# A change to a kernel

A Trainium2 kernel in Tile. Each change is traced through the code before it is run; then its result is given, and at the end why.

## The inputs

From the reference program:

~~~python
D_MODEL = 1024
BATCH = 1
SEQ = 512
DEPTH = 1
LRU_WIDTH = 1024
LRU_BLOCKS = 16
LRU_BLOCK_W = LRU_WIDTH // LRU_BLOCKS
CONV_WIDTH = 4
LRU_C = 8.0
HEAD_DIM = 64
N_Q_HEADS = 16
N_KV_HEADS = 4
Q_PER_KV = N_Q_HEADS // N_KV_HEADS
ATTN_WIDTH = N_Q_HEADS * HEAD_DIM
KV_WIDTH = N_KV_HEADS * HEAD_DIM
WINDOW = 128
BLOCK = 128
ROPE_THETA = 10000.0
D_FF = 2816
MACARON_SCALE = 0.5
NORM_EPS = 1e-6
MASK_VALUE = -1e30
IN_WIDTH = 2 * LRU_WIDTH + ATTN_WIDTH + 2 * KV_WIDTH + 2 * D_MODEL
IN_SPLITS = (
    LRU_WIDTH,
    2 * LRU_WIDTH,
    2 * LRU_WIDTH + ATTN_WIDTH,
    2 * LRU_WIDTH + ATTN_WIDTH + KV_WIDTH,
    2 * LRU_WIDTH + ATTN_WIDTH + 2 * KV_WIDTH,
    2 * LRU_WIDTH + ATTN_WIDTH + 2 * KV_WIDTH + D_MODEL,
)
kernel_name = "hybrid_rglru_swa_sink_macaron_block"
_drawn_inputs = setup_inputs
def setup_inputs(seed: int = 0) -> dict:
    key = jax.random.key(seed)
    ks = jax.random.split(key, 24)
    def nrm(k, shape, scale):
        return jax.random.normal(k, shape, jnp.float32) * scale
    def gain(k, shape):
        return 1.0 + 0.05 * jax.random.normal(k, shape, jnp.float32)
    u = jax.random.uniform(ks[13], (DEPTH, LRU_WIDTH), jnp.float32, minval=0.9, maxval=0.999)
    a0 = u ** (1.0 / LRU_C)
    lam = jnp.log(a0) - jnp.log1p(-a0)
    return {
        "x": nrm(ks[0], (BATCH, SEQ, D_MODEL), 1.0),
        "ffn1_pre_g": gain(ks[1], (DEPTH, D_MODEL)),
        "ffn1_w_gu": nrm(ks[2], (DEPTH, D_MODEL, 2 * D_FF), D_MODEL ** -0.5),
        "ffn1_w_down": nrm(ks[3], (DEPTH, D_FF, D_MODEL), D_FF ** -0.5),
        "ffn1_post_g": gain(ks[4], (DEPTH, D_MODEL)),
        "mix_pre_g": gain(ks[5], (DEPTH, D_MODEL)),
        "w_in": nrm(ks[6], (DEPTH, D_MODEL, IN_WIDTH), D_MODEL ** -0.5),
        "conv_w": nrm(ks[7], (DEPTH, CONV_WIDTH, LRU_WIDTH), CONV_WIDTH ** -0.5),
        "conv_b": nrm(ks[8], (DEPTH, LRU_WIDTH), 0.01),
        "lru_w_a": nrm(ks[9], (DEPTH, LRU_BLOCKS, LRU_BLOCK_W, LRU_BLOCK_W), LRU_BLOCK_W ** -0.5),
        "lru_b_a": nrm(ks[10], (DEPTH, LRU_WIDTH), 0.01),
        "lru_w_x": nrm(ks[11], (DEPTH, LRU_BLOCKS, LRU_BLOCK_W, LRU_BLOCK_W), LRU_BLOCK_W ** -0.5),
        "lru_b_x": nrm(ks[12], (DEPTH, LRU_WIDTH), 0.01),
        "lru_lambda": lam,
        "attn_sinks": nrm(ks[14], (DEPTH, N_Q_HEADS), 0.5),
        "w_proj_lru": nrm(ks[15], (DEPTH, LRU_WIDTH, D_MODEL), LRU_WIDTH ** -0.5),
        "w_proj_attn": nrm(ks[16], (DEPTH, ATTN_WIDTH, D_MODEL), ATTN_WIDTH ** -0.5),
        "w_out": nrm(ks[17], (DEPTH, D_MODEL, D_MODEL), D_MODEL ** -0.5),
        "mix_post_g": gain(ks[18], (DEPTH, D_MODEL)),
        "ffn2_pre_g": gain(ks[19], (DEPTH, D_MODEL)),
        "ffn2_w_gu": nrm(ks[20], (DEPTH, D_MODEL, 2 * D_FF), D_MODEL ** -0.5),
        "ffn2_w_down": nrm(ks[21], (DEPTH, D_FF, D_MODEL), D_FF ** -0.5),
        "ffn2_post_g": gain(ks[22], (DEPTH, D_MODEL)),
    }
def setup_inputs(seed=0):
    import zlib
    import numpy as np
    out = dict(_drawn_inputs(seed))
    spreads = {}
    factors = {'lru_b_a': 32.715, 'lru_b_x': 22.541, 'attn_sinks': 4.726, 'ffn2_post_g': 3.575}
    for name, (base, spread) in spreads.items():
        noise = np.random.default_rng([zlib.crc32(name.encode()), seed]).standard_normal(out[name].shape)
        drawn = base * np.exp(spread * noise) if base else spread * noise
        out[name] = __import__('jax').numpy.asarray(drawn.astype(out[name].dtype))
    for name, factor in factors.items():
        out[name] = (out[name] * factor).astype(out[name].dtype)
    return out
~~~

## The kernel

This version passes the check below.

~~~python
from contextlib import ExitStack
import concourse.bass as bass
import concourse.tile as tile
from concourse import mybir
from concourse.masks import make_identity
from concourse._compat import with_exitstack
F32 = mybir.dt.float32
F32R = mybir.dt.float32r
AF = mybir.ActivationFunctionType
ALU = mybir.AluOpType
AX = mybir.AxisListType
PSUM = bass.MemoryType.PSUM
DRAM = bass.MemoryType.DRAM
P = 128
Y0, Y1 = 2, 2
W0, W1 = 3, 2
TA = (6, 6, 5)
TF = {"b1": (3, 3, 3, 3), "b2": (3, 3, 3, 4)}
AT0, AT1 = (2, 3, 4, 5, 6, 7), (0, 1)
T = 512
NT = T // P
D = 1024
KD = D // P
FF = 2816
KF = FF // P
EPS = 1e-6
NH = 16
NKV = 4
HD = 64
SQRT_2_PI = 0.7978845608028654
GELU_C = 0.044715
@with_exitstack
def hybrid_block_kernel(ctx, tc, x, gains, gu1, dn1, w_x, w_gate, w_qkv, w_gl, w_ga, w_pl, w_pa,
                        w_o, gu2, dn2, vecs, bd, sinks, rope, mask, out):
    nc = tc.nc
    V, A, G, PE, SP = nc.vector, nc.scalar, nc.gpsimd, nc.tensor, nc.sync
    const = ctx.enter_context(tc.tile_pool(name="const", bufs=1))
    upool = ctx.enter_context(tc.tile_pool(name="upool", bufs=1))
    big = ctx.enter_context(tc.tile_pool(name="big", bufs=15))
    rawp = ctx.enter_context(tc.tile_pool(name="rawp", bufs=3))
    t4p = ctx.enter_context(tc.tile_pool(name="t4p", bufs=5))
    t2p = ctx.enter_context(tc.tile_pool(name="t2p", bufs=10))
    small = ctx.enter_context(tc.tile_pool(name="small", bufs=8))
    psum = ctx.enter_context(tc.tile_pool(name="psum", bufs=8, space=PSUM))
    dram = ctx.enter_context(tc.tile_pool(name="dram", bufs=1, space=DRAM))
    def bank(name):
        return psum.tile([P, 512], F32, name=name, tag="bank")
    def t4(name, dtype=F32):
        return t4p.tile([P, 1024], dtype, name=name, tag="t4")
    def t2(name, dtype=F32):
        return t2p.tile([P, 512], dtype, name=name, tag="t2")
    def b8(name, shape, dtype=F32):
        return big.tile(shape, dtype, name=name, tag="b8")
    def sm(name, n=1):
        return small.tile([P, n], F32, name=name, tag=f"sm{n}")
    worder = []
    for gu, dn in ((gu1, dn1), (gu2, dn2)):
        worder += [gu[j, i] for j in range(KF) for i in range(2)]
        worder += [dn[c] for c in range(KF)]
        if gu is gu1:
            worder += [w_x[c] for c in range(4)] + [w_qkv[0, i] for i in range(4)]
            worder += [w_x[c] for c in range(4, 8)] + [w_qkv[1, i] for i in range(4)]
            worder += [w_gate[c] for c in range(8)] + [w_qkv[2, i] for i in range(4)]
            worder += [w[c] for c in range(8) for w in (w_gl, w_pl)]
            worder += [w[c] for c in range(8) for w in (w_ga, w_pa)]
            worder += [w_o[c] for c in range(8)]
    AHEAD = 2
    RAHEAD = 3
    raws = []
    wready = []
    wdma = []
    wpos = [0]
    def wload(upto):
        while len(raws) < min(upto, len(worder)):
            n = len(raws)
            raw = rawp.tile([P, 1024], F32, name=f"wraw{n}", tag="wraw")
            wdma.append(SP.dma_start(raw, worder[n]))
            raws.append(raw)
    def wsplit(upto):
        while len(wready) < min(upto, len(worder)):
            n = len(wready)
            w = b8(f"w{n}", [P, 2, 1024], F32R)
            A.copy(w[:, 0, :], raws[n])
            V.tensor_tensor(out=w[:, 1, :], in0=raws[n], in1=w[:, 0, :].bitcast(F32),
                                               op=ALU.subtract)
            wready.append((w[:, 0, :], w[:, 1, :]))
            wload(n + 1 + RAHEAD)
    def wget():
        i = wpos[0]
        wpos[0] += 1
        wsplit(i + 1 + AHEAD)
        return wready[i]
    live = []
    def start(gen):
        n = next(gen, None)
        if n is not None:
            live.append([gen, n])
    def tick():
        for item in list(live):
            item[1] -= 1
            if item[1] <= 0:
                n = next(item[0], None)
                if n is None:
                    live.remove(item)
                else:
                    item[1] = n
    def mm3(o, ah, al, bh, bl, start, stop):
        PE.matmul(o, lhsT=ah, rhs=bh, start=start, stop=False)
        PE.matmul(o, lhsT=ah, rhs=bl, start=False, stop=False)
        PE.matmul(o, lhsT=al, rhs=bh, start=False, stop=stop)
    def gain_pair(i, n, name):
        t = b8(name, [P, 2, D])
        for j in range(n):
            (SP if name == "g_pre1" else A).dma_start(t[:, j, :], gains[i + j].partition_broadcast(P))
        return t[:, 0, :], t[:, 1, :]
    xv = x.rearrange("(t p) d -> t p d", p=P)
    ov = out.rearrange("(t p) d -> t p d", p=P)
    xin = []
    for t in range(NT):
        xt = b8(f"x_{t}", [P, 2, D])
        SP.dma_start(xt[:, 0, :], xv[t])
        xin.append(xt)
        if t == 0:
            g_pre = gain_pair(0, 1, "g_pre1")[0]
        if t >= 1:
            wload(t)
    ident = const.tile([P, P], F32, name="ident")
    make_identity(nc, ident)
    mhalf = const.tile([P, 1], F32, name="mhalf")
    G.memset(mhalf, -0.5)
    def rstd(ms, name):
        r = sm(name)
        G.tensor_tensor(out=r, in0=ms, in1=mhalf, op=ALU.pow)
        return r
    def new_u(name):
        uh = upool.tile([P, KD, T], F32R, name=f"{name}h", tag="uh")
        ul = upool.tile([P, KD, T], F32R, name=f"{name}l", tag="ul")
        return uh, ul
    def normalise(h, un, t, g, name):
        ms = sm(f"{name}ms{t}")
        A.activation(un, h, AF.Square, scale=1.0 / 32.0, accum_out=ms)
        me = sm(f"{name}me{t}")
        V.tensor_scalar_add(me, ms, EPS)
        r = rstd(me, f"{name}r{t}")
        V.scalar_tensor_tensor(out=un, in0=h, scalar=r, in1=g, op0=ALU.mult, op1=ALU.mult)
        return un
    def to_features(un, t, u, name):
        uh, ul = u
        for half in range(2):
            b = bank(f"{name}tp{t}{half}")
            for i in range(4):
                k = 4 * half + i
                PE.transpose(out=b[:, i * P:(i + 1) * P], in_=un[:, k * P:(k + 1) * P], identity=ident)
            bv = b.rearrange("p (k t) -> p k t", k=4)
            sl = (slice(None), slice(4 * half, 4 * half + 4), slice(t * P, (t + 1) * P))
            A.copy(uh[sl], bv)
            V.tensor_tensor(out=ul[sl], in0=bv, in1=uh[sl].bitcast(F32), op=ALU.subtract)
    def post_norm(banks, t, g, rh, scale, name, dst=None):
        ms2 = sm(f"{name}ps{t}", 2)
        res, h = rh[:, 0, :], rh[:, 1, :]
        junk = t4(f"{name}sq{t}")
        cols = (slice(0, 512), slice(512, 1024))
        for i in range(2):
            A.activation(junk[:, cols[i]], banks[i], AF.Square, scale=1.0 / 32.0, accum_out=ms2[:, i:i + 1])
            V.scalar_tensor_tensor(out=h[:, cols[i]], in0=banks[i], scalar=scale, in1=g[:, cols[i]],
                                   op0=ALU.mult, op1=ALU.mult)
        me = sm(f"{name}pe{t}")
        V.tensor_scalar(out=me, in0=ms2[:, 0:1], scalar1=ms2[:, 1:2], scalar2=EPS, op0=ALU.add, op1=ALU.add)
        r = rstd(me, f"{name}pr{t}")
        if dst is None:
            V.scalar_tensor_tensor(out=h, in0=h, scalar=r, in1=res, op0=ALU.mult, op1=ALU.add)
            return h
        for i in range(2):
            V.scalar_tensor_tensor(out=h[:, cols[i]], in0=h[:, cols[i]], scalar=r, in1=res[:, cols[i]],
                                   op0=ALU.mult, op1=ALU.add)
            (SP if i == 0 else A).dma_start(dst[:, cols[i]], h[:, cols[i]])
    def feat_chunk(b, w, u, tok):
        wh, wl = w
        for k in range(KD):
            ks = slice(k * P, (k + 1) * P)
            mm3(b[:, tok], wh[:, ks], wl[:, ks], u[0][:, k, tok], u[1][:, k, tok], k == 0, k == KD - 1)
    ALL = slice(0, T)
    HALVES = (slice(0, T // 2), slice(T // 2, T))
    def first_four(u, name, done):
        first = []
        for i in range(4):
            first.append((wget(), bank(f"{name}{i}")))
        for tok in HALVES:
            for i, (w, b) in enumerate(first):
                feat_chunk(b, w, u, tok)
                tick()
                if tok is HALVES[1]:
                    done(i, b)
    def split_chunk(p, ph, pl, i):
        A.copy(ph[:, i, :], p[:, i, :])
        V.tensor_tensor(out=pl[:, i, :], in0=p[:, i, :], in1=ph[:, i, :].bitcast(F32), op=ALU.subtract)
    def gate_up(u, name):
        ps = []
        sp = []
        def split(c):
            if c % 4 == 0:
                sp.append((b8(f"{name}ph{c // 4}", [P, 4, T], F32R), b8(f"{name}pl{c // 4}", [P, 4, T], F32R)))
            split_chunk(ps[c // 4], *sp[-1], c % 4)
        def chunk(c):
            if c + 2 < KF and c >= 2:
                split(c + 2)
            return sp[c // 4]
        def tail(j, bg, bu):
            if j % 4 == 0:
                ps.append(b8(f"{name}p{j // 4}", [P, 4, T]))
            s = t2(f"{name}s{j}")
            A.activation(s, bg, AF.Tanh, scale=0.5)
            V.scalar_tensor_tensor(out=s, in0=s, scalar=1.0, in1=bg, op0=ALU.add, op1=ALU.mult)
            V.scalar_tensor_tensor(out=ps[-1][:, j % 4, :], in0=s, scalar=0.5, in1=bu, op0=ALU.mult, op1=ALU.mult)
        bs = []
        def done(i, b):
            bs.append(b)
            if i % 2 == 1:
                tail(i // 2, bs[i - 1], b)
        first_four(u, f"{name}f", done)
        for j in range(2, KF):
            bb = []
            for i in range(2):
                w = wget()
                b = bank(f"{name}g{j}{i}")
                feat_chunk(b, w, u, ALL)
                tick()
                bb.append(b)
            tail(j, *bb)
            if j >= KF - 4:
                split(j - KF + 4)
        return chunk
    def token_out(chunk, n, epilogue, name, TAIL):
        banks = {}
        def block(t, c, w, half):
            ph, pl = chunks[c]
            ts_ = slice(t * P, (t + 1) * P)
            if (t, half) not in banks:
                banks[t, half] = bank(f"{name}o{t}{half}")
            ns = slice(half * 512, (half + 1) * 512)
            mm3(banks[t, half], ph[:, c % 4, ts_], pl[:, c % 4, ts_], w[0][:, ns], w[1][:, ns], c == 0, c == n - 1)
        chunks = {}
        tail = []
        for c in range(n):
            w = wget()
            chunks[c] = chunk(c)
            if c < n - TAIL:
                for t in range(NT):
                    for half in range(2):
                        block(t, c, w, half)
                tick()
            else:
                tail.append((c, w))
        for t in range(NT):
            for half in range(2):
                for c, w in tail:
                    block(t, c, w, half)
            start(epilogue(t, (banks[t, 0], banks[t, 1])))
            tick()
    def boundary(src, dst, g_post, g_pre, u, scale, name):
        rhs = []
        def residual():
            t = len(rhs)
            if t < NT:
                rh = b8(f"{name}rh{t}", [P, 2, D])
                A.dma_start(rh[:, 0, :], src[t])
                rhs.append(rh)
        residual()
        residual()
        def epilogue(t, banks):
            residual()
            h = post_norm(banks, t, g_post, rhs[t], scale, f"{name}q", dst[t] if g_pre is None else None)
            if g_pre is None:
                return
            un = normalise(h, t4(f"{name}un{t}"), t, g_pre, f"{name}n")
            A.dma_start(dst[t], h)
            yield TF[name][t]
            to_features(un, t, u, f"{name}n")
        return epilogue
    u1 = new_u("u1")
    def first_norm(t):
        un = normalise(xin[t][:, 0, :], xin[t][:, 1, :], t, g_pre, "n1")
        if t >= 2:
            yield t - 1
        to_features(un, t, u1, "n1")
    for t in range(NT):
        start(first_norm(t))
        if t < 2:
            wsplit(t + 1)
    chunk1 = gate_up(u1, "f1")
    g_post, g_pre = gain_pair(1, 2, "g_b1")
    u2 = new_u("u2")
    hs = [dram.tile([P, D], F32, name=f"h_spill{t}") for t in range(NT)]
    token_out(chunk1, KF, boundary(xv, hs, g_post, g_pre, u2, 0.5, "b1"), "f1", TA[0])
    vec = const.tile([P, 8, KD], F32, name="vec")
    sink = const.tile([P, NH], F32, name="sink")
    cs = const.tile([P, 2, NT, HD // 2], F32, name="cs")
    msk = const.tile([P, 2 * P], F32, name="msk")
    with tc.issue_after(wdma[2 * KF].ins):
        SP.dma_start(vec, vecs)
        SP.dma_start(sink, sinks.partition_broadcast(P))
        SP.dma_start(cs, rope)
        SP.dma_start(msk, mask)
    hb = const.tile([P, 2, KD], F32, name="hb")
    V.tensor_scalar_mul(hb, vec[:, 5:7, :], 0.5)
    lam = vec[:, 7, :]
    sp = const.tile([P, KD], F32, name="sp")
    z = const.tile([P, KD], F32, name="z")
    q2 = const.tile([P, KD], F32, name="q2")
    A.activation(z, lam, AF.Abs)
    A.activation(z, z, AF.Exp, scale=-1.0)
    V.tensor_scalar_add(q2, z, 2.0)
    V.reciprocal(q2, q2)
    V.tensor_tensor(out=z, in0=z, in1=q2, op=ALU.mult)
    V.tensor_tensor(out=q2, in0=z, in1=z, op=ALU.mult)
    V.tensor_scalar_mul(sp, q2, 1.0 / 17.0)
    for d in range(15, 1, -2):
        V.scalar_tensor_tensor(out=sp, in0=sp, scalar=1.0 / d, in1=q2, op0=ALU.add, op1=ALU.mult)
    V.scalar_tensor_tensor(out=sp, in0=sp, scalar=1.0, in1=z, op0=ALU.add, op1=ALU.mult)
    V.tensor_scalar(out=z, in0=lam, scalar1=-1.0, scalar2=0.0, op0=ALU.mult, op1=ALU.max)
    V.scalar_tensor_tensor(out=sp, in0=sp, scalar=2.0, in1=z, op0=ALU.mult, op1=ALU.add)
    nsp = const.tile([P, KD], F32, name="nsp")
    V.tensor_scalar_mul(nsp, sp, -4.0)
    bdt = []
    for i in range(2):
        raw = t4(f"bdraw{i}")
        A.dma_start(raw, bd[i])
        t = b8(f"bd{i}", [P, 2, D], F32R)
        A.copy(t[:, 0, :], raw)
        V.tensor_tensor(out=t[:, 1, :], in0=raw, in1=t[:, 0, :].bitcast(F32), op=ALU.subtract)
        bdt.append(t)
    def lru_chunk(c, b, a4, m4, bx4, last):
        i = c % 4
        xc = t2(f"xc{c}")
        A.activation(xc, b, AF.Identity, scale=vec[:, 3, c:c + 1], bias=vec[:, 4, c:c + 1])
        for s in range(1, 4):
            V.scalar_tensor_tensor(out=xc[:, s:], in0=b[:, :T - s], scalar=vec[:, 3 - s, c:c + 1], in1=xc[:, s:],
                                   op0=ALU.mult, op1=ALU.add)
        xh, xl = t2(f"xch{c}", F32R), t2(f"xcl{c}", F32R)
        A.copy(xh, xc)
        V.tensor_tensor(out=xl, in0=xc, in1=xh.bitcast(F32), op=ALU.subtract)
        yield Y1 if c >= 4 else Y0
        cb = slice(c * P, (c + 1) * P)
        br, bi = bank(f"r{c}"), bank(f"i{c}")
        mm3(br, bdt[0][:, 0, cb], bdt[0][:, 1, cb], xh, xl, True, True)
        mm3(bi, bdt[1][:, 0, cb], bdt[1][:, 1, cb], xh, xl, True, True)
        tr = t2(f"tr{c}")
        A.activation(tr, br, AF.Tanh, scale=0.5, bias=hb[:, 0, c:c + 1])
        ti = bx4[:, i, :]
        A.activation(ti, bi, AF.Tanh, scale=0.5, bias=hb[:, 1, c:c + 1])
        V.scalar_tensor_tensor(out=ti, in0=ti, scalar=1.0, in1=xc, op0=ALU.add, op1=ALU.mult)
        A.activation(a4[:, i, :], tr, AF.Exp, scale=nsp[:, c:c + 1], bias=nsp[:, c:c + 1])
        A.activation(tr, tr, AF.Tanh, scale=nsp[:, c:c + 1], bias=nsp[:, c:c + 1])
        A.activation(m4[:, i, :], a4[:, i, :], AF.Square)
        V.scalar_tensor_tensor(out=m4[:, i, :], in0=m4[:, i, :], scalar=1.0, in1=tr, op0=ALU.add, op1=ALU.mult)
        if not last:
            return
        yield 1
        V.tensor_scalar_min(m4, m4, 0.0)
        A.activation(m4, m4, AF.Sqrt, scale=-0.25)
        for i in range(4):
            yield 1
            V.tensor_tensor(out=bx4[:, i, :], in0=bx4[:, i, :], in1=m4[:, i, :], op=ALU.mult)
            V.tensor_tensor_scan(out=m4[:, i, :], data0=a4[:, i, :], data1=bx4[:, i, :], initial=0.0,
                                 op0=ALU.mult, op1=ALU.add)
    hl = []
    def x_group(gi):
        a4, m4, bx4 = (b8(f"{n}{gi}", [P, 4, T]) for n in ("la", "lm", "lb"))
        hl.append(m4)
        cr = range(4 * gi, 4 * gi + 4)
        if gi == 0:
            first_four(u2, "x", lambda c, b: start(lru_chunk(c, b, a4, m4, bx4, c == cr[-1])))
        else:
            for c in cr:
                w = wget()
                b = bank(f"x{c}")
                feat_chunk(b, w, u2, ALL)
                tick()
                start(lru_chunk(c, b, a4, m4, bx4, c == cr[-1]))
    def qkv_group(gi, unit=lambda i: None):
        bs = [bank(f"qkv{gi}_{t}") for t in range(NT)]
        for kk in range(4):
            wh, wl = wget()
            for t in range(NT):
                for k2 in range(2):
                    k = 2 * kk + k2
                    ns = slice(k2 * 512, (k2 + 1) * 512)
                    ts_ = slice(t * P, (t + 1) * P)
                    mm3(bs[t], u2[0][:, k, ts_], u2[1][:, k, ts_], wh[:, ns], wl[:, ns], k == 0, k == KD - 1)
            tick()
            unit(kk)
        return bs
    def rotate(b, n, t, name):
        zv = b[:, :n * HD].rearrange("p (h e) -> p h e", e=HD // 2)
        sh = [P, 2 * n, HD // 2]
        za, zb = t2(f"{name}a"), t2(f"{name}b")
        av = za[:, :n * HD].rearrange("p (h e) -> p h e", e=HD // 2)
        bv = zb[:, :n * HD].rearrange("p (h e) -> p h e", e=HD // 2)
        V.tensor_tensor(out=av, in0=zv, in1=cs[:, 0, t:t + 1, :].broadcast_to(sh), op=ALU.mult)
        V.tensor_tensor(out=bv, in0=zv, in1=cs[:, 1, t:t + 1, :].broadcast_to(sh), op=ALU.mult)
        a5 = av.rearrange("p (h two) e -> p h two e", two=2)
        b5 = bv.rearrange("p (h two) e -> p h two e", two=2)
        G.tensor_tensor(out=a5[:, :, 0, :], in0=a5[:, :, 0, :], in1=b5[:, :, 1, :], op=ALU.subtract)
        G.tensor_tensor(out=a5[:, :, 1, :], in0=a5[:, :, 1, :], in1=b5[:, :, 0, :], op=ALU.add)
        return za[:, :n * HD].rearrange("p (h e) -> p h e", e=HD)
    def kv_tile(b, t, kp, vt):
        ko = rotate(b, NKV, t, f"ko{t}")
        ks = t4(f"ks{t}", F32R).rearrange("p (s g u e) -> p s g u e", s=2, g=NKV, u=2)
        kb = ko.rearrange("p g (u e) -> p g u e", u=1).broadcast_to([P, NKV, 2, HD])
        A.copy(ks[:, 0], kb)
        V.tensor_tensor(out=ks[:, 1], in0=kb, in1=ks[:, 0].bitcast(F32), op=ALU.subtract)
        vv = b[:, NKV * HD:].rearrange("p (g e) -> p g e", e=HD)
        A.copy(vt[:, t, :, 0, :], vv)
        V.tensor_tensor(out=vt[:, t, :, 1, :], in0=vv, in1=vt[:, t, :, 0, :].bitcast(F32), op=ALU.subtract)
        yield 1 + t
        for s in range(2):
            b = bank(f"kt{t}{s}")
            for g in range(NKV):
                PE.transpose(out=b[:, g * P:(g + 1) * P],
                             in_=ks[:, s, g].rearrange("p u e -> p (u e)").bitcast(F32), identity=ident)
            for i in range(2):
                bv = b[:, 2 * i * P:(2 * i + 2) * P].rearrange("p (g k) -> p g k", g=2)
                if s == 0:
                    A.copy(kp[i][:, s, t], bv)
                else:
                    V.tensor_copy(kp[i][:, s, t], bv)
    def q_tile(b, t, gi, qt):
        qo = rotate(b, 8, t, f"qo{gi}{t}")
        qs = t4(f"qs{gi}{t}", F32R).rearrange("p (h s e) -> p h s e", h=8, s=2)
        A.copy(qs[:, :, 0, :], qo)
        V.tensor_tensor(out=qs[:, :, 1, :], in0=qo, in1=qs[:, :, 0, :].bitcast(F32), op=ALU.subtract)
        yield 1 + t
        for half in range(2):
            b = bank(f"qtp{gi}{t}{half}")
            for i in range(4):
                PE.transpose(out=b[:, i * P:(i + 1) * P],
                             in_=qs[:, 4 * half + i].rearrange("p s e -> p (s e)").bitcast(F32), identity=ident)
            bv = b.rearrange("p (h k) -> p h k", h=4)
            dst = qt[t // 2][:, t % 2, 4 * half:4 * half + 4, :]
            if half == 0:
                A.copy(dst, bv)
            else:
                V.tensor_copy(dst, bv)
    def attend(g, n, qt, kp, vt, y):
        nm = f"at{g}{n}"
        nk = 1 if n == 0 else 2
        W = nk * P
        tiles = slice(n - nk + 1, n + 1)
        s = t4(f"{nm}s")[:, :4 * W].rearrange("p (h w) -> p h w", h=4)
        mk = msk[:, 2 * P - W:].rearrange("p (o w) -> p o w", o=1).broadcast_to([P, 2, W])
        for half in range(2):
            b = bank(f"{nm}b{half}")
            for i in range(2):
                q = qt[n // 2][:, n % 2, (g % 2) * 4 + 2 * half + i, :]
                o = b[:, i * W:(i + 1) * W].rearrange("p (a k) -> p a k", a=nk)
                for sgn in range(2):
                    PE.matmul(o, lhsT=q, rhs=kp[g // 2][:, sgn, tiles, g % 2, :], start=sgn == 0, stop=sgn == 1)
            V.scalar_tensor_tensor(out=s[:, 2 * half:2 * half + 2, :],
                                   in0=b[:, :2 * W].rearrange("p (h w) -> p h w", h=2), scalar=HD ** -0.5, in1=mk,
                                   op0=ALU.mult, op1=ALU.add)
        sk = sink[:, 4 * g:4 * g + 4]
        mx = sm(f"{nm}m", 4)
        V.reduce_max(mx, s, axis=AX.X)
        V.tensor_tensor(out=mx, in0=mx, in1=sk, op=ALU.max)
        es = sm(f"{nm}e", 4)
        V.tensor_tensor(out=es, in0=sk, in1=mx, op=ALU.subtract)
        V.tensor_scalar_mul(mx, mx, -1.0)
        ss = sm(f"{nm}ss", 4)
        for j in range(4):
            A.activation(s[:, j, :], s[:, j, :], AF.Exp, bias=mx[:, j:j + 1], accum_out=ss[:, j:j + 1])
        A.activation(es, es, AF.Exp)
        V.tensor_tensor(out=ss, in0=ss, in1=es, op=ALU.add)
        V.reciprocal(ss, ss)
        G.tensor_tensor(out=s, in0=s, in1=ss.rearrange("p (h o) -> p h o", o=1).broadcast_to([P, 4, W]), op=ALU.mult)
        yield W0
        pt = []
        for kb in range(nk):
            b = bank(f"{nm}t{kb}")
            for j in range(4):
                PE.transpose(out=b[:, j * P:(j + 1) * P], in_=s[:, j, kb * P:(kb + 1) * P], identity=ident)
            ph, pl = t2(f"{nm}ph{kb}", F32R), t2(f"{nm}pl{kb}", F32R)
            A.copy(ph, b)
            V.tensor_tensor(out=pl, in0=b, in1=ph.bitcast(F32), op=ALU.subtract)
            pt.append((ph, pl))
        yield W1
        o = bank(f"{nm}o")
        for kb in range(nk):
            v = vt[:, n - nk + 1 + kb, g].rearrange("p s e -> p (s e)")
            for i in range(2):
                PE.matmul(o, lhsT=v, rhs=pt[kb][i], start=kb + i == 0, stop=kb + i == nk)
        r = g % 2
        own, oth = slice(HD * r, HD * r + HD), slice(HD * (1 - r), HD * (1 - r) + HD)
        tmp = t2(f"{nm}c")
        A.copy(tmp[own, :], o[oth, :])
        V.tensor_tensor(out=y[own, :, n * P:(n + 1) * P], in0=o[own, :].rearrange("p (h q) -> p h q", h=4),
                        in1=tmp[own, :].rearrange("p (h q) -> p h q", h=4), op=ALU.add)
    yl = []
    def gate_chunk(c):
        w = wget()
        b = bank(f"gt{c}")
        feat_chunk(b, w, u2, ALL)
        if c % 4 == 0:
            yl.append((b8(f"ylh{c}", [P, 4, T], F32R), b8(f"yll{c}", [P, 4, T], F32R)))
        p = t2(f"gp{c}")
        A.activation(p, b, AF.Square)
        V.scalar_tensor_tensor(out=p, in0=p, scalar=1.0 / GELU_C, in1=b, op0=ALU.add, op1=ALU.mult)
        A.activation(p, p, AF.Tanh, scale=SQRT_2_PI * GELU_C)
        V.scalar_tensor_tensor(out=p, in0=p, scalar=1.0, in1=b, op0=ALU.add, op1=ALU.mult)
        V.scalar_tensor_tensor(out=p, in0=p, scalar=0.5, in1=hl[c // 4][:, c % 4, :], op0=ALU.mult, op1=ALU.mult)
        yh, yo = yl[-1]
        A.copy(yh[:, c % 4, :], p)
        V.tensor_tensor(out=yo[:, c % 4, :], in0=p, in1=yh[:, c % 4, :].bitcast(F32), op=ALU.subtract)
        tick()
    def sig_gate(c, src, name):
        w = wget()
        b = bank(f"{name}g{c}")
        feat_chunk(b, w, u2, ALL)
        s = t2(f"{name}s{c}")
        A.activation(s, b, AF.Tanh, scale=0.5)
        tick()
        wh, wl = wget()
        b = bank(f"{name}p{c}")
        for k in range(KD):
            ks = slice(k * P, (k + 1) * P)
            sh, sl = src[k // 4]
            mm3(b, wh[:, ks], wl[:, ks], sh[:, k % 4, :], sl[:, k % 4, :], k == 0, k == KD - 1)
        tick()
        return s, b
    x_group(0)
    bs = qkv_group(0)
    kp = [b8(f"kp{i}", [P, 2, NT, 2, P], F32R) for i in range(2)]
    vt = b8("vt", [P, NT, NKV, 2, HD], F32R)
    for t in range(NT):
        start(kv_tile(bs[t], t, kp, vt))
    x_group(1)
    def q_group(gi, unit=lambda i: None):
        bs = qkv_group(1 + gi, unit)
        qt = [b8(f"qt{gi}{i}", [P, 2, 8, P], F32R) for i in range(2)]
        for t in range(NT):
            start(q_tile(bs[t], t, gi, qt))
        return qt
    q0 = q_group(0)
    y0 = b8("ya0", [P, 4, T])
    todo = [(g, n) for n in range(NT) for g in range(2)]
    def next_attend(*a):
        if todo:
            g, n = todo.pop(0)
            start(attend(g, n, q0 if g < 2 else q1, kp, vt, y0 if g < 2 else y1))
    for c in range(KD):
        gate_chunk(c)
        if c in AT0:
            next_attend()
    q1 = q_group(1, lambda i: next_attend() if i in AT1 else None)
    y1 = b8("ya1", [P, 4, T])
    ya = []
    def split_y(src, name):
        d = b8(f"{name}h", [P, 4, T], F32R), b8(f"{name}l", [P, 4, T], F32R)
        ya.append(d)
        for i in range(4):
            split_chunk(src, *d, i)
            yield 1
    m1 = []
    todo += [(g, n) for n in range(NT) for g in range(2, 4)]
    for c in range(KD):
        s, b = sig_gate(c, yl, "gl")
        if c % 4 == 0:
            m1.append(b8(f"m1{c}", [P, 4, T]))
        V.scalar_tensor_tensor(out=m1[-1][:, c % 4, :], in0=s, scalar=1.0, in1=b, op0=ALU.add, op1=ALU.mult)
        if c == 2:
            start(split_y(y0, "ya0"))
        next_attend()
        if c % 2 == 1:
            next_attend()
    while live:
        tick()
    start(split_y(y1, "ya1"))
    while live:
        tick()
    mg = []
    for c in range(KD):
        s, b = sig_gate(c, ya, "ga")
        if c % 4 == 0:
            mg.append((b8(f"mgh{c}", [P, 4, T], F32R), b8(f"mgl{c}", [P, 4, T], F32R)))
        V.scalar_tensor_tensor(out=s, in0=s, scalar=1.0, in1=b, op0=ALU.add, op1=ALU.mult)
        V.tensor_tensor(out=s, in0=s, in1=m1[c // 4][:, c % 4, :], op=ALU.add)
        mh, ml = mg[-1]
        A.mul(mh[:, c % 4, :], s, 0.5)
        V.scalar_tensor_tensor(out=ml[:, c % 4, :], in0=s, scalar=0.5, in1=mh[:, c % 4, :].bitcast(F32),
                               op0=ALU.mult, op1=ALU.subtract)
    g_post, g_pre = gain_pair(3, 2, "g_b2")
    u3 = new_u("u3")
    hs2 = [dram.tile([P, D], F32, name=f"h2_spill{t}") for t in range(NT)]
    token_out(lambda c: mg[c // 4], KD, boundary(hs, hs2, g_post, g_pre, u3, 1.0, "b2"), "wo", TA[1])
    chunk2 = gate_up(u3, "f2")
    g_post, _ = gain_pair(5, 1, "g_b3")
    token_out(chunk2, KF, boundary(hs2, ov, g_post, None, None, 0.5, "b3"), "f2", TA[2])
_VECS = ["conv_b", "lru_b_a", "lru_b_x", "lru_lambda"]
def _layout(inputs):
    import numpy as np
    c = np.ascontiguousarray
    f = {k: np.asarray(v)[0] for k, v in inputs.items()}
    a = {}
    a["x"] = c(f["x"])
    a["gains"] = np.stack([f[n] for n in ("ffn1_pre_g", "ffn1_post_g", "mix_pre_g", "mix_post_g",
                                          "ffn2_pre_g", "ffn2_post_g")])
    def gu(w):
        return c(w.reshape(KD, P, 2, KF, P).transpose(3, 2, 1, 0, 4).reshape(KF, 2, P, D))
    def chunks(w):
        return c(w.reshape(KD, P, KD, P).transpose(2, 1, 0, 3).reshape(KD, P, D))
    a["gu1"], a["dn1"] = gu(f["ffn1_w_gu"]), c(f["ffn1_w_down"].reshape(KF, P, D))
    w = f["w_in"]
    a["w_x"], a["w_gate"] = chunks(w[:, D:2 * D]), chunks(w[:, :D])
    qkv = np.stack([w[:, 3072:3584], w[:, 2048:2560], w[:, 2560:3072]])
    a["w_qkv"] = c(qkv.reshape(3, 4, 2, P, 512).transpose(0, 1, 3, 2, 4).reshape(3, 4, P, 1024))
    a["w_gl"], a["w_ga"] = chunks(w[:, 3584:4608]), chunks(w[:, 4608:])
    a["w_pl"] = chunks(f["w_proj_lru"])
    wa = f["w_proj_attn"].reshape(2, 2, 4, HD, D).transpose(0, 2, 1, 3, 4).reshape(D, D)
    a["w_pa"] = chunks(wa)
    a["w_o"] = c(f["w_out"].reshape(KD, P, D))
    a["gu2"], a["dn2"] = gu(f["ffn2_w_gu"]), c(f["ffn2_w_down"].reshape(KF, P, D))
    vec = [f["conv_w"][i] for i in range(4)] + [f[n] for n in _VECS]
    a["vecs"] = c(np.stack(vec).reshape(8, KD, P).transpose(2, 0, 1))
    bd = np.zeros((2, 2, HD, KD, 2, HD), np.float32)
    wb = np.stack([f["lru_w_a"], f["lru_w_x"]]).reshape(2, KD, 2, HD, HD)
    for r in range(2):
        bd[:, r, :, :, r, :] = wb[:, :, r].transpose(0, 2, 1, 3)
    a["bd"] = bd.reshape(2, P, D)
    a["sinks"] = f["attn_sinks"]
    half = HD // 2
    inv = (10000.0 ** (-np.arange(half) / half)).astype(np.float32)
    ang = np.arange(T, dtype=np.float32)[:, None] * inv[None, :]
    a["rope"] = c(np.stack([np.cos(ang), np.sin(ang)]).astype(np.float32).reshape(2, NT, P, half).transpose(2, 0, 1, 3))
    qi, si = np.arange(P)[:, None], np.arange(2 * P)[None, :]
    a["mask"] = np.where((si > qi) & (si <= qi + P), 0.0, -1e30).astype(np.float32)
    return a
_OUTS = [((1, 512, 1024), "float32")]
def kernel(**inputs):
    import numpy as _np
    import concourse.bacc as _bacc
    import concourse.tile as _tile
    from concourse import mybir as _mybir
    from concourse.bass_utils import run_bass_kernel_spmd as _run
    nc = _bacc.Bacc("TRN2", target_bir_lowering=False, num_devices=1)
    arrays, args = {}, []
    for name, a in _layout(inputs).items():
        arrays[f"in_{name}_dram"] = a
        args.append(nc.dram_tensor(f"in_{name}_dram", a.shape, _mybir.dt.from_np(a.dtype), kind="ExternalInput").ap())
    shape, dtype = _OUTS[0]
    o = nc.dram_tensor("out_0_dram", shape, _mybir.dt.from_np(_np.dtype(dtype)), kind="ExternalOutput").ap()
    args.append(o[0])
    with _tile.TileContext(nc) as tc:
        hybrid_block_kernel(tc, *args)
    r = _run(nc, [arrays], core_ids=[0])
    return r.results[0]["out_0_dram"]
~~~

## The check

Each version is built for the chip and then run in the instruction-level simulator with its race detector on. The run must end, and the outputs must be finite and agree with the reference within bounds. A version can fail by a data race, a semaphore race, a deadlock, NaN or inf, wrong values, a read of memory that it has not written, or a refusal by the build. The simulator fills memory that was never written with NaN and refuses most reads of bytes that still belong to an earlier tile. Tile gives a tile its slot at its first write; tiles of one tag take their slots in the order in which the code first writes them, while other ready work may be reordered; a deadlock over slots is found when the kernel is built.

## Change 1, to the kernel above

~~~diff
--- before.py
+++ after.py
@@ -16,7 +16,7 @@
 W0, W1 = 3, 2
 TA = (6, 6, 5)
 TF = {"b1": (3, 3, 3, 3), "b2": (3, 3, 3, 4)}
-AT0, AT1 = (2, 3, 4, 5, 6, 7), (0, 1)
+AT0, AT1 = (2,  3, 4, 5, 6), (2,)
 T = 512
 NT = T // P
 D = 1024
@@ -82,7 +82,7 @@
             w = b8(f"w{n}", [P, 2, 1024], F32R)
             A.copy(w[:, 0, :], raws[n])
             V.tensor_tensor(out=w[:, 1, :], in0=raws[n], in1=w[:, 0, :].bitcast(F32),
-                                               op=ALU.subtract)
+                            op=ALU.subtract)
             wready.append((w[:, 0, :], w[:, 1, :]))
             wload(n + 1 + RAHEAD)
     def wget():
~~~

### Trace

1. The diff, in order.
 - Hunk 1: `AT0` loses 7 and `AT1` goes from `(0, 1)` to `(2,)`. This moves calls of `next_attend`, hence `attend` bodies that read `q0`, `kp`, `vt` and write `y0` (tag b8), with PSUM tag bank and tags t4, t2, sm.
 - Hunk 2: only the indentation of `op=ALU.subtract)` in `wsplit`. The double space in `(2,  3, ...` is also cosmetic.

2. Hunk 2: the continuation stays inside the same parentheses. Operands and order are unchanged, so this closes at once.

3. How many attends are issued? `todo = [(g, n) for n in range(NT) for g in range(2)]` holds 8 entries: (0,0),(1,0),(0,1),(1,1),(0,2),(1,2),(0,3),(1,3). The old calls numbered 6+2=8. The new ones number 5+1=6. The gate loop pops through (0,2) at c=6; the qkv loop pops (1,2) at `unit(2)`. (0,3) and (1,3) remain.

4. Are the two lost? `todo += [(g, n) for n in range(NT) for g in range(2, 4)]` appends 8, making 10. The gl loop calls `next_attend` once per c and again on odd c, 12 calls in all. Every attend is therefore started. Operand choice `q0 if g < 2 else q1` and `y0 if g < 2 else y1` still gives the leftovers q0 and y0.

5. Is (1,2) complete in time? It starts after the tick of kk=2 with count W0=3. The kk=3 tick gives 2. The two ticks of gl c=0 give 1, then 0: the transposes run and it yields W1=2. The ticks of c=1 give 1, then 0: the y0 write is issued. That precedes c=2, so this entry closes.

6. When does (0,3) write y0? `sig_gate` ticks twice. After gl c=0, `next_attend` starts (0,3), count 3. The c=1 ticks give 2, 1. The first c=2 tick gives 0: the transposes and `pt` run, yielding 2. The second c=2 tick gives 1. Its last part, `V.tensor_tensor(out=y[own, :, n * P:(n + 1) * P], ...`, comes on the first tick of c=3.

7. When does (1,3) write y0? It starts after c=1, count 3. The c=2 ticks give 2, 1. The first c=3 tick runs the transposes, the second gives 1, and the y0 write falls on the first tick of c=4.

8. Who reads y0? `if c == 2: start(split_y(y0, "ya0"))`. `start` calls `next(gen, None)`, so `split_chunk(src, *d, 0)` is issued immediately after the second tick of c=2. It executes `A.copy(ph[:, i, :], p[:, i, :])` with i=0, reading y0[:, 0, 0:512] on all 128 partitions.

9. Are columns 384:512 written by then? Only attends with n=3 write `n * P:(n + 1) * P` = 384:512. The g=0 one covers partitions 0:64 and the g=1 one 64:128. Steps 6 and 7 place both after the copy in the code. No other line writes y0, and no memset covers it. Tile derives dependencies from traced order, so the later write waits behind the read rather than feeding it.

10. Did the former schedule meet this? (1,3) started at kk=1: the ticks of kk=2 and kk=3 left 1, c=0's first tick ran the transposes, and c=1's first tick wrote y0. That was before c=2, so the former limit held and the new one misses it by three ticks for (1,3) and one for (0,3).

11. The later split chunks: on the first c=3 tick, (0,3) sits before the split in `live`, so i=1 sees partitions 0:64 complete, but 64:128 are still missing. Chunk i=3, on the first c=4 tick, comes after (1,3). Chunks 0, 1 and 2 are all affected.

12. Could slots stop the build first? The second q0 tile is held until the scores of (1,3), after c=1. At that point kp 2, vt 1, q0 1, y0 1, yl 4, q1 2, m1 1 and weights 3 make 15 of 15. The q0 tile's release needs only tags bank, t4 and sm, with no later b8 tile, so no cycle appears.

13. The y0 tile takes its slot at the first attend's write, in a pool of 15 slots cycled through many weight tiles. Bytes in columns 384:512 have therefore not been written under y0 and still belong to an earlier tile. The simulator refuses such a read. This lies in fixed code order and holds on every schedule. NaN or wrong values would only follow if the read were let through. The forecast is a refused read in the first chunk of `split_y`.

Verdict before the run: it reads memory that it has not written, or goes out of bounds (chance of passing: 3 in 100).

### Result

The version read memory that it had not written, or went out of bounds.

~~~text
RuntimeError: Attempt to read data for sbuf tensor ya0_3544 (id: 357) accessed memory that's potentially conflicting with
  - w87_3731 (line 53, id: 373)
~~~

## Trying a fix

Steps 8, 9 and 13 found it: `ya0_3544` (id 357) is y0, read by `split_y` before columns 384:512 exist; `w87_3731` (id 373) is the gate weight of c=5 left in those bytes. The split must follow (1,3); c=7 also keeps b8 within 15.

~~~diff
--- before.py
+++ after.py
@@ -567,5 +567,5 @@
             m1.append(b8(f"m1{c}", [P, 4, T]))
         V.scalar_tensor_tensor(out=m1[-1][:, c % 4, :], in0=s, scalar=1.0, in1=b, op0=ALU.add, op1=ALU.mult)
-        if c == 2:
+        if c == 7:
             start(split_y(y0, "ya0"))
         next_attend()
~~~

The last y0 write comes on the first tick of c=4, so all four split chunks now follow it, and `while live` drains them before `ya` is used. The longer life of y0 costs b8: in mid-loop kp 1, vt 1, q1 1, y0 1, y1 1, yl 4, m1 2 and weights 3 make 14; at c=7, with kp and q1 gone and two split tiles added, 14 again. The shifted attends still press on t2, whose peak is 10 of 10; that is the remaining risk. Chance of passing: 88 in 100.

The patched version passed the check.

The run confirms that with the split at `c == 7` the attends of n=3 write `y0` before it is read, and that b8 and t2 suffice; the patched version was not run on a chip. The patch cures the fault and keeps the new `AT0` and `AT1`. It gives up the interleaving of the first split with the gl loop's later chunks. `split_y(y1, "ya1")` needs no mending: it starts after `while live` has drained.

## Why change 1 failed

Tile orders a read only behind writes that stand before it in the code, so every write by a tick-driven generator to bytes that a line reads must be issued before that line. Nothing in `if c == 2` waits for the attends. Before the change (1,3) started at kk=1 and wrote on the first tick of gl c=1, and that margin alone protected the line.

A chip's output would be wrong too (not run): by the code's own order chunks 0, 1 and 2 of the split read stale weight values for tokens 384 to 511 and feed them to the attention projection.

The trace in hindsight. The forecast was right. Steps 6 to 9 decided it, and the counts hold on recount: one tick late for (0,3), three for (1,3), chunks 0, 1 and 2 affected, 15 of 15 slots in step 12. The result settles the doubt of step 12, since the build went through to a read. The patched version moves only the start of the split, and its pass bears out steps 6 to 9.

To carry over. When a change moves the starts of tick-driven generators, count ticks from each start to its writes of the bytes that the reader needs, and compare with the fixed loop index, here `c == 2`, at which those bytes are read.
